# A change to a kernel

A Trainium2 kernel in raw Bass. Each change is traced through the code before it is run; then its result is given, and at the end why.

## The inputs

From the reference program:

~~~python
D_MODEL = 1024
BATCH = 1
SEQ = 1024
DEPTH = 1
DEC_BATCH = 1
DEC_SEQ = 64
PAST_LEN = 256
CHUNK = 64
N_META = 16
D_CONV = D_MODEL // 2
CONV_WIDTH = 3
RET_HEADS = 4
RET_HEAD_DIM = 128
D_RET = RET_HEADS * RET_HEAD_DIM
D_MIX = D_CONV + D_RET
D_FF = 4 * D_MODEL
ROPE_BASE = 10000.0
NORM_EPS = 1e-6
GN_EPS = 1e-5
D_IN = 3 * D_CONV + 4 * D_RET
IN_SPLITS = (D_CONV, 2 * D_CONV, 3 * D_CONV, 3 * D_CONV + D_RET, 3 * D_CONV + 2 * D_RET, 3 * D_CONV + 3 * D_RET)
kernel_name = "hymba_shortconv_retnet_stream_step"
_drawn_inputs = setup_inputs
def setup_inputs(seed: int = 0) -> dict:
    key = jax.random.key(seed)
    ks = jax.random.split(key, 14)
    f32 = jnp.float32
    return {
        "x_prompt": jax.random.normal(ks[0], (BATCH, SEQ, D_MODEL), f32),
        "x_sample": jax.random.normal(ks[1], (DEC_BATCH, DEC_SEQ, D_MODEL), f32),
        "state_conv": jax.random.normal(ks[2], (DEPTH, DEC_BATCH, CONV_WIDTH - 1, D_CONV), f32),
        "state_ret": 0.5 * jax.random.normal(ks[3], (DEPTH, DEC_BATCH, RET_HEADS, RET_HEAD_DIM, RET_HEAD_DIM), f32),
        "meta_tokens": jax.random.normal(ks[4], (N_META, D_MODEL), f32),
        "norm_mix_w": 1.0 + 0.02 * jax.random.normal(ks[5], (DEPTH, D_MODEL), f32),
        "w_in": jax.random.normal(ks[6], (DEPTH, D_MODEL, D_IN), f32) * D_MODEL ** -0.5,
        "conv_w": jax.random.normal(ks[7], (DEPTH, CONV_WIDTH, D_CONV), f32) * CONV_WIDTH ** -0.5,
        "ret_gn_w": 1.0 + 0.02 * jax.random.normal(ks[8], (DEPTH, D_RET), f32),
        "w_out": jax.random.normal(ks[9], (DEPTH, D_MIX, D_MODEL), f32) * D_MIX ** -0.5,
        "norm_ffn_w": 1.0 + 0.02 * jax.random.normal(ks[10], (DEPTH, D_MODEL), f32),
        "w_up": jax.random.normal(ks[11], (DEPTH, D_MODEL, D_FF), f32) * D_MODEL ** -0.5,
        "w_down": jax.random.normal(ks[12], (DEPTH, D_FF, D_MODEL), f32) * D_FF ** -0.5,
        "norm_final_w": 1.0 + 0.02 * jax.random.normal(ks[13], (D_MODEL,), f32),
    }
def setup_inputs(seed=0):
    import zlib
    import numpy as np
    out = dict(_drawn_inputs(seed))
    spreads = {}
    factors = {'ret_gn_w': 21.857, 'norm_ffn_w': 10.561, 'norm_final_w': 20.413, 'state_conv': 5.04}
    for name, (base, spread) in spreads.items():
        noise = np.random.default_rng([zlib.crc32(name.encode()), seed]).standard_normal(out[name].shape)
        drawn = base * np.exp(spread * noise) if base else spread * noise
        out[name] = __import__('jax').numpy.asarray(drawn.astype(out[name].dtype))
    for name, factor in factors.items():
        out[name] = (out[name] * factor).astype(out[name].dtype)
    return out
~~~

## The kernel

This version passes the check below. Parts that the changes do not touch are left out, as marked.

~~~python
from contextlib import ExitStack
import numpy as np
import concourse.bass as bass
from concourse import mybir
F32 = mybir.dt.float32
F32R = mybir.dt.float32r
ALU = mybir.AluOpType
ACT = mybir.ActivationFunctionType
P = 128
D = 1024
SEQ = 1024
SAMPLE = 64
PAST = 256
META = 16
DC = 512
HEADS = 4
HD = 128
FF = 4 * D
# ... lines 19 to 21 left out
KT = D // P
TX = META + SEQ + SAMPLE
TY = SEQ + SAMPLE
TP = TY + SAMPLE
TILES = (TY + P - 1) // P
# ... lines 27 to 33 left out
CONV = [(0, SEQ, META - 2), (SEQ, SAMPLE, META + SEQ)]
# ... lines 35 to 41 left out
STEPS = ["kC", "UC", "kA", "UA", "sC", "sA", "oC", "oA", "kB", "UB", "tC", "tA", "sB", "oB", "tB"]
# ... lines 43 to 69 left out
COPIES = [(P6, 0), (P6, 1), (P6, 2), (P6, 3), (P3, 0), (P3, 1), (P3, 2), (P3, 3)]
NPROD = 30
NDVE, NCOPY = len(DVE_ADDS), len(COPIES)
# ... lines 73 to 79 stand in the diff
    half = HD // 2
    inv = (np.float32(10000.0) ** (-np.arange(half, dtype=np.float32) / np.float32(half))).astype(np.float32)
    pos = np.concatenate([np.arange(SEQ), np.arange(SAMPLE) + PAST, np.array(META_AT) - META]).astype(np.float32)
# ... lines 83 to 87 left out
    scale = HD ** -0.5
    for h in range(HEADS):
        lg = np.log(1.0 - 2.0 ** (-5.0 - h))
        head[h, :, :P] = np.where(j[None, :] >= j[:, None], np.exp(-(j[:, None] + 1) * lg), 0.0) * scale
        head[h, :, C_KDEC] = np.exp((P - 1 - j) * lg) * scale
        head[h, SAMPLE:SAMPLE + META, C_KMETA] = np.exp((META - 1 - np.array(META_AT)) * lg) * scale
        head[h, :SAMPLE, C_KSAMP] = np.exp((SAMPLE - 1 - j[:SAMPLE]) * lg) * scale
# ... lines 95 to 97 left out
        head[h, :, C_G64] = np.exp(SAMPLE * lg)
    return {"c_cos": cos, "c_sin": sin, "c_head": head.astype(np.float32), "c_ident": np.eye(P, dtype=np.float32)}
def build(nc, x_prompt, x_sample, state_conv, state_ret, meta_tokens, norm_mix_w, w_in, conv_w, ret_gn_w,
# ... lines 101 to 103 left out
    with ctx:
        base = (nc.sbuf_base + 31) // 32 * 32
        place = {"at": base}
        def region(size):
            at = place["at"]
            place["at"] = at + (size + 31) // 32 * 32
            return at
        def sb(name, shape, at, dt=F32):
            return nc.alloc_sbuf_tensor_at(name, shape, dt, offset=at)
        r1 = region(2 * KT * TX * 4)
        hn_hi = sb("hn_hi", [P, KT, TX], r1, F32R)
        hn_lo = sb("hn_lo", [P, KT, TX], r1 + KT * TX * 4, F32R)
        wo_hi = sb("wo_hi", [P, KT, D], r1, F32R)
        wo_lo = sb("wo_lo", [P, KT, D], r1 + KT * TX * 4, F32R)
# ... lines 118 to 130 left out
        f12 = sb("f12", [P, SAMPLE], at1)
# ... lines 132 to 134 left out
        tmp0 = sb("tmp0", [P, 512], at1)
        assert at1 + 2048 <= r1 + 2 * KT * TX * 4
        r2 = region(KT * (TP + TY) * 4)
        v_all = sb("v_all", [P, HEADS, TILES, HD], r2)
        xr = sb("xr", [P, 4, D], r2 + HEADS * TP * 4)
        wv_hi = sb("wv_hi", [P, KT, 512], r2 + KT * TP * 4, F32R)
        wv_lo = sb("wv_lo", [P, KT, 512], r2 + KT * TP * 4 + KT * 2048, F32R)
        wv_raw = sb("wv_raw", [P, KT, 512], r2 + KT * TP * 4 + KT * 2048)
        mid_hi = sb("mid_hi", [P, KT, TP], r2, F32R)
# ... lines 144 to 150 stand in the diff
        tmp3 = sb("tmp3", [P, 512], r_norm + 2048)
        kd = sb("kd", [P, 4, HD], r_norm)
        kdC = sb("kdC", [P, 2, HD], r_norm + 2048)
        s_in = sb("s_in", [P, HD], r_norm + 3072)
        s_new = sb("s_new", [P, HD], r_norm + 3584)
        ident = sb("ident", [P, P], region(512))
        bn = sb("bn", [P, 4, 6], region(96))
        mv = sb("mv", [P, 2], region(8))
        gs = sb("gs", [P, 3, 4], region(48))
        small = sb("small", [P, 4, 4], region(64))
        fin = sb("fin", [P, TILES, 4], region(TILES * 16))
        eps = sb("eps", [P, 1], region(4))
        r3 = place["at"]
        u = sb("u", [P, TX + 2], region((TX + 2) * 4))
        junk = sb("junk", [P, D], r3)
        y = sb("y", [P, TY], region(TY * 4))
        cos_t = sb("cos_t", [P, TX], region(TX * 4))
        sin_t = sb("sin_t", [P, TX], region(TX * 4))
        qT = sb("qT", [P, SEQ + P], region((SEQ + P) * 4))
        kT = sb("kT", [P, SEQ + P], region((SEQ + P) * 4))
        vg = sb("vg", [P, TY], region(TY * 4))
        sm = sb("sm", [P, 4, P], region(2048))
        on = sb("on", [P, 4, HD], region(2048))
        st = sb("st", [P, 5, HD], region(2560))
        smC = sb("smC", [P, P], region(512))
        onC = sb("onC", [P, HD], region(512))
        rot = sb("rot", [P, BLK], region(BLK * 4))
        hc = sb("hc", [P, NCONST], region(NCONST * 4))
        gnw = sb("gnw", [P, 1], region(4))
        cw = sb("cw", [P, 3], region(12))
        hist = sb("hist", [P, 2], region(8))
        end2 = place["at"]
        place["at"] = r3
        h = sb("h", [P, TILES, D], region(TILES * D * 4))
        r_hw = region(2 * D * 4)
        hw = sb("hw", [P, 2, D], r_hw)
        dr = sb("dr", [P, 2, 2, 512], r_hw)
        r_tmp1 = region(2048)
        tmp1 = sb("tmp1", [P, 512], r_tmp1)
# ... lines 190 to 193 left out
        ps = [ctx.enter_context(nc.psum_tensor(f"ps{n}", [P, 512], F32)) for n in range(8)]
        def T1(t):
            return (1, 4) if t == 2 else [(2, 5), (6, 7)][t % 2]
        RET = [6, 7]
        def sem(name):
            return ctx.enter_context(nc.semaphore(name))
# ... lines 200 to 262 left out
        prod_done = sem("prod_done")
# ... lines 264 to 267 left out
        fin_step = sem("fin_step")
        fin_sd = sem("fin_sd")
        fold_in = sem("fold_in")
        fold_done = sem("fold_done")
        fin_add = sem("fin_add")
        fin_rec = sem("fin_rec")
        y_scaled = sem("y_scaled")
# ... lines 275 to 281 stand in the diff
        w_up_t = w_up[0].rearrange("(k p) n -> p k n", p=P)
        w_out_t = w_out[0].rearrange("(k p) n -> p k n", p=P)
        w_down_t = w_down[0].rearrange("(k p) n -> p k n", p=P)
        meta_d, xp_d, xs_d = meta_tokens, x_prompt[0], x_sample[0]
        def x_rows(t):
            lo, hi = t * P, min((t + 1) * P, TX)
            out = []
            for src, a, b in ((xp_d, 0, SEQ), (xs_d, SEQ, TY), (meta_d[META - 2:META, :], TY, TY + 2), (meta_d[0:META - 2, :], TY + 2, TX)):
                s, e = max(lo, a), min(hi, b)
                if s < e:
                    out.append((src[s - a:e - a, :], s - lo, e - s))
            return out
        def rows(t):
            return min(P, TY - t * P)
# ... lines 296 to 335 left out
        def bank_of(p, q):
            return ps[(BANK1 if p in IN_BANK1 else BANK2)[q]]
# ... lines 338 to 348 left out
                    "S2": fr[:, 0, 512:1024], "f1": fr[:, 0, SEQ:TY], "f2": fr[:, 1, SEQ:TY], "f12": f12[:, :]}[name]
        DR = {"B11": 0, "B12": 1, "B21": 2, "B22": 3}
        def d_source(name):
# ... lines 352 to 357 stand in the diff
        @block.sync
        def _(sp):
            def load_x(t):
                if t >= 4:
                    sp.wait_ge(xt_done, t - 3)
                for src, at, n in x_rows(t):
                    sp.dma_start(xr[at:at + n, t % 4, :], src).then_inc(x_in[t % 4], 16)
            def load_in(i, n):
                off = UNITS[n // 2][1] + i * P
                s = n % 2
                sp.dma_start(raw[:, s, :].rearrange("p (k c) -> p k c", k=4),
# ... lines 369 to 390 left out
            sp.dma_start(normw[:, :], norm_mix_w[0:1, :].broadcast_to([P, D])).then_inc(row_in, 16)
# ... lines 392 to 410 left out
            def load_out(m):
# ... lines 412 to 415 left out
                sp.dma_start(raw[:, s, :], w_out_t[:, k, nh * 512:nh * 512 + 512]).then_inc(raw_in[s], 16)
# ... lines 417 to 422 left out
            sp.dma_start(normw[:, :], norm_ffn_w[0:1, :].broadcast_to([P, D])).then_inc(normw_in, 16)
# ... lines 424 to 430 left out
            sp.dma_start(h[0:SAMPLE, 8, :], xs_d).then_inc(h_rest_in, 16)
            sp.dma_start(h[:, 4:8, :], xp_d[4 * P:, :].rearrange("(t p) n -> p t n", p=P)).then_inc(h_rest_in, 16)
            def load_ffn(g, kind, a, half, n, extra):
# ... lines 434 to 436 left out
                sp.dma_start(raw[:, s, :].rearrange("p (k c) -> p k c", k=4),
                             w_up_t[:, 4 * half:4 * half + 4, bass.ds(col, P)]).then_inc(raw_in[s], 16)
            def load_down(g, first):
                if first:
                    sp.wait_ge(ht_done, TILES)
                else:
                    sp.wait_ge(d_ready, ND_PARTS * g)
                for k in range(2):
                    for nh in range(2):
                        src = w_down_t[:, bass.ds(g * 2 + k, 1), nh * 512:nh * 512 + 512].rearrange("p a c -> p (a c)")
                        sp.dma_start(dr[:, k, nh, :], src).then_inc(dr_in[2 * k + nh], 16)
# ... lines 448 to 462 left out
            sp.wait_ge(pool_add, NCOPY * G_LAST + 4)
            sp.dma_start(normw[:, :], norm_final_w.rearrange("(a n) -> a n", a=1).broadcast_to([P, D])).then_inc(normw_in, 16)
# ... lines 465 to 478 stand in the diff
                s = n % 2
                act.wait_ge(raw_in[s], 16 * (i * NU + n // 2 + 1))
# ... lines 481 to 484 left out
                act.activation(ws_hi[:, s], raw[:, s, :].rearrange("p (k c) -> p k c", k=4), ACT.Copy).then_inc(w_hi, 1)
            def root(t):
# ... lines 487 to 490 left out
                act.activation(junk[0:n, :], xr[0:n, t % 4, :], ACT.Square, accum_out=small[0:n, t % 4, 0:1]).then_inc(ss_ready, 1)
                act.wait_ge(ss_ready, t + 1)
                act.activation(small[0:n, t % 4, 1:2], small[0:n, t % 4, 0:1], ACT.Sqrt, scale=1.0 / D,
                               bias=eps[0:n, :]).then_inc(sd_ready, 1)
            def hi_parts(t):
                n = xrows(t)
                act.wait_ge(xt_done, t + 1)
                for b in range(2):
                    act.activation(hn_hi[:, 4 * b:4 * b + 4, t * P:t * P + n],
                                   ps[T1(t)[b]][:, 0:4 * n].rearrange("p (k c) -> p k c", k=4),
                                   ACT.Copy).then_inc(hn_hi_ready, 1)
            def wv_hi_part(k):
                act.wait_ge(wv_in[k], 16)
                act.activation(wv_hi[:, k, :], wv_raw[:, k, :], ACT.Copy).then_inc(wv_hi_ready, 1)
            def take_v(t):
# ... lines 506 to 509 left out
                act.activation(v_all[0:n, :, t, :], ps[t % 2 * 3][0:n, :].rearrange("p (a c) -> p a c", a=HEADS),
                               ACT.Copy).then_inc(v_taken, 1)
            act.wait_ge(eps_ready, 1)
            act.activation(small[:, 3, 3:4], eps[:, :], ACT.Sqrt)
# ... lines 514 to 540 left out
            def take_unit(i, uname, j):
# ... lines 542 to 544 left out
                bank = ps[set_of(un) + j]
                if j == 0:
                    act.wait_ge(proj_dve, NX + i * 12)
                if uname == "g":
                    act.activation(vg[:, col:col + n], bank[:, 0:n], ACT.Silu).then_inc(proj_act, 1)
                elif j < 2:
                    act.activation(u[:, META + col:META + col + n], bank[:, 0:n], ACT.Copy).then_inc(proj_act, 1)
                else:
# ... lines 553 to 555 left out
                    act.activation(u[:, META - 2:META], bank[:, m + SAMPLE:n], ACT.Copy).then_inc(proj_act, 1)
            def take_step(i, name):
                bank = ps[RET[STEPS.index(name) % 2]]
                if name in BY_ACT:
                    act.wait_ge(ret_done, i * NS + n_step(name))
                if name == "kC":
                    act.wait_ge(head_in, 16 * 5 * (i + 1))
                    act.activation(kdC[SAMPLE:SAMPLE + META, 0, :], bank[SAMPLE:SAMPLE + META, 0:HD], ACT.Copy,
                                   scale=hc[SAMPLE:SAMPLE + META, C_KMETA:C_KMETA + 1])
                    act.activation(kdC[0:SAMPLE, 1, :], bank[0:SAMPLE, 0:HD], ACT.Copy,
                                   scale=hc[0:SAMPLE, C_KSAMP:C_KSAMP + 1]).then_inc(ret_act, 1)
                elif name in ("kA", "kB"):
                    act.activation(kd[:, :, :], bank[:, :].rearrange("p (c e) -> p c e", c=4), ACT.Copy,
                                   scale=hc[:, C_KDEC:C_KDEC + 1]).then_inc(ret_act, 1)
                elif name in ("oC", "oA", "oB"):
                    w, n = (1, SAMPLE) if name == "oC" else (4, P)
                    act.wait_ge(var_ready, i * 3 + ["oC", "oA", "oB"].index(name) + 1)
                    act.activation(small[0:n, 1, 0:w], small[0:n, 0, 0:w], ACT.Sqrt).then_inc(gsd_ready, 1)
                elif name in ("tC", "tA", "tB"):
                    act.wait_ge(ret_dve, i * len(BY_DVE) + n_dve(name))
                    col, n = {"tC": (SEQ, SAMPLE), "tA": (0, 512), "tB": (512, 512)}[name]
                    src = onC[:, 0:SAMPLE] if name == "tC" else on[:, :, :].rearrange("p c e -> p (c e)")
                    act.activation(mid_hi[:, bass.ds(i + 4, 1), col:col + n].rearrange("p a c -> p (a c)"), src, ACT.Copy).then_inc(mix_hi_ready, 1)
            def tap0(i):
                act.wait_ge(proj_dve, NX + i * 12 + 9)
                act.wait_ge(head_in, 16 * 5 * (i + 1))
                act.activation(u[:, META + SEQ:META + SEQ + 2], hist[:, :], ACT.Copy).then_inc(act_step, 1)
# ... lines 583 to 586 left out
            def conv_hi(i, j):
                act.wait_ge(proj_dve, NX + i * 12 + 9 + j + 1)
                col, n = CGQ[j]
                act.activation(mid_hi[:, bass.ds(i, 1), col:col + n].rearrange("p a c -> p (a c)"),
                               y[:, col:col + n], ACT.Copy).then_inc(mix_hi_ready, 1)
            def split_out(m):
                s, before = raw_slot(H_OUT + m)
                act.wait_ge(raw_in[s], 16 * (before + 1))
                act.activation(wo_hi[:, m // 2, m % 2 * 512:m % 2 * 512 + 512], raw[:, s, :], ACT.Copy).then_inc(w_hi, 1)
# ... lines 596 to 624 left out
            def ht_hi(p):
# ... lines 626 to 628 left out
                for b in range(2):
                    act.activation(mid_hi[:, 4 * b:4 * b + 4, t * P:t * P + n],
                                   ps[HT_PAIRS[p % 2][b]][:, 0:4 * n].rearrange("p (k c) -> p k c", k=4),
                                   ACT.Copy).then_inc(ht_hi_ready, 1)
            def rms(p):
                t = OUT_TILES[p]
                n = rows(t)
                for nh in range(2):
# ... lines 637 to 639 left out
                    act.activation(tmp0[0:n, :], h[0:n, t, nh * 512:nh * 512 + 512], ACT.Square,
                                   accum_out=fin[0:n, t, nh:nh + 1]).then_inc(ms2_ready, 1)
                act.wait_ge(ms2_ready, 3 * p + 1)
                act.activation(fin[0:n, t, 2:3], fin[0:n, t, 0:1], ACT.Identity, scale=1.0 / D, bias=eps[0:n, :]).then_inc(ms2_ready, 1)
                act.wait_ge(ms2_ready, 3 * p + 3)
                act.activation(fin[0:n, t, 3:4], fin[0:n, t, 1:2], ACT.Sqrt, scale=1.0 / D, bias=fin[0:n, t, 2:3]).then_inc(sd2_ready, 1)
            def split_ffn(g, kind, a, half):
# ... lines 647 to 649 left out
                act.activation(ws_hi[:, half], raw[:, s, :].rearrange("p (k c) -> p k c", k=4), ACT.Copy).then_inc(w_hi, 1)
# ... lines 651 to 663 left out
            def d_hi(g, name):
# ... lines 665 to 668 left out
                act.activation(do_hi[:, d_slot(name), :], d_source(name), ACT.Copy).then_inc(d_hi_ready, 1)
            def relu(g, a, j):
                col, w = CGY[j]
                act.wait_ge(up_done, 6 * g + 3 * a + UP_ORDER[a].index(j) + 1)
                act.activation(fr[:, a, col:col + w], ps[a * 3 + j][:, 0:w], ACT.Relu).then_inc(relu_done, 1)
            def square(g, a, j):
                col, w = CGY[j]
                act.wait_ge(relu_done, 6 * g + 3 * a + UP_ORDER[a].index(j) + 1)
                act.activation(fr[:, a, col:col + w], fr[:, a, col:col + w], ACT.Square).then_inc(fr_ready, 1)
            def f_hi(g, name):
# ... lines 679 to 683 left out
                dst = sf[:, ["f1", "f2", "f12"].index(name), 0:SAMPLE] if name in ("f1", "f2", "f12") else fo_hi[:, f_slot(name), :]
                act.activation(dst, f_source(name), ACT.Copy).then_inc(f_hi_ready, 1)
            def copy_out(g, p, q):
                k = COPIES.index((p, q))
                act.wait_ge(prod_done, NPROD * g + n_prod(p, q))
                act.wait_ge(pool_add, NCOPY * g + k + 1)
                act.activation(tmp(k), bank_of(p, q)[:, :], ACT.Copy).then_inc(act_copy, 1)
# ... lines 691 to 696 left out
            def group(g, first):
                act.wait_ge(prod_done, NPROD * g + 1)
# ... lines 699 to 740 left out
                act.activation(sf[:, 3, :], sf[:, 0, :].bitcast(F32), ACT.Copy, scale=-1.0).then_inc(neg_ready, 1)
# ... lines 742 to 753 left out
                group(g, False)
            def fold(nh):
                act.activation([tmp0, tmp1][nh][0:SAMPLE, :], h[SAMPLE:P, TILES - 1, nh * 512:nh * 512 + 512],
                               ACT.Copy).then_inc(fold_in, 1)
# ... lines 758 to 783 stand in the diff
                d_hi(g, "B21")
                act.wait_ge(pool_add, NCOPY * g + 4)
                act.wait_ge(samp_add, 2 * g)
# ... lines 787 to 807 left out
                relu(g, 1, 2)
                square(g, 1, 2)
                f_hi(g, "f2")
# ... lines 811 to 819 stand in the diff
            chain = {"n": 0, "base": 0}
            def link(ins):
                chain["n"] += 1
                ins.then_inc(dve_step, 1)
                dve.wait_ge(dve_step, chain["n"] + chain["base"])
            def mean_square(src, n, slot):
                dve.bn_stats(bn[0:n, 0, :], src[:, 0:512])
                link(dve.bn_stats(bn[0:n, 1, :], src[:, 512:1024]))
                link(dve.bn_aggr(mv[0:n, :], bn[0:n, 0:2, :]))
                link(dve.scalar_tensor_tensor(small[0:n, slot, 0:1], mv[0:n, 0:1], mv[0:n, 0:1], mv[0:n, 1:2], ALU.mult, ALU.add))
                return dve.tensor_scalar(small[0:n, slot, 0:1], small[0:n, slot, 0:1], EPS, None, ALU.add)
            def split_in(i, n):
                dve.wait_ge(w_hi, i * HALVES + n + 1)
                s = n % 2
                dve.tensor_tensor(ws_lo[:, s], raw[:, s, :].rearrange("p (k c) -> p k c", k=4),
                                  ws_hi[:, s].bitcast(F32), ALU.subtract).then_inc(w_split, 1)
            dve.sem_inc(proj_dve, NX)
            dve.sem_inc(prod_done, 1)
# ... lines 838 to 842 left out
            dve.memset(eps[:, :], EPS).then_inc(eps_ready, 1)
            dve.memset(on[:, :, :], 0.0).then_inc(warm_ready, 1)
            def normed(t):
                n = xrows(t)
                dve.wait_ge(sd_ready, t + 1)
                link(dve.reciprocal(small[0:n, t % 4, 2:3], small[0:n, t % 4, 1:2]))
                dve.scalar_tensor_tensor(xr[0:n, t % 4, :], xr[0:n, t % 4, :], small[0:n, t % 4, 2:3], normw[0:n, :],
                                         ALU.mult, ALU.mult).then_inc(xn_ready, 1)
            def lo_parts(t):
                n = xrows(t)
                for b in range(2):
                    dve.wait_ge(hn_hi_ready, 2 * t + b + 1)
                    sl = (slice(None), slice(4 * b, 4 * b + 4), slice(t * P, t * P + n))
                    last = dve.tensor_tensor(hn_lo[sl], ps[T1(t)[b]][:, 0:4 * n].rearrange("p (k c) -> p k c", k=4),
                                             hn_hi[sl].bitcast(F32), ALU.subtract)
# ... lines 858 to 861 left out
            link(dve.memset(onC[:, :], 0.0))
            names = [x[0] for x in UNITS]
            def rotary(dst, bank, col, n, at, before):
                dve.tensor_tensor(dst[:, at:at + n], bank[:, 0:n], cos_t[:, col:col + n], ALU.mult)
                dve.wait_ge(proj_dve, before)
                dve.tensor_tensor(rot[0:64, 0:n], bank[64:128, 0:n], sin_t[0:64, col:col + n], ALU.mult)
                link(dve.tensor_tensor(rot[64:128, 0:n], bank[0:64, 0:n], sin_t[64:128, col:col + n], ALU.mult))
                return dve.tensor_tensor(dst[:, at:at + n], dst[:, at:at + n], rot[:, 0:n], ALU.add)
# ... lines 870 to 894 left out
            def take_unit(i, uname, j):
                un = names.index(uname)
                dve.wait_ge(proj_done, i * 3 * NU + 3 * un + j + 1)
                bank = ps[set_of(un) + j]
                col, n = UNITS[un][2][j]
                if uname == "k":
                    rotary(kT, bank, col, n, col, NX + i * 12 + j).then_inc(proj_dve, 1)
                elif uname == "q":
                    rotary(qT, bank, col, n, col, NX + i * 12 + 3 + j).then_inc(proj_dve, 1)
                elif uname == "c":
                    dve.wait_ge(proj_act, i * 6 + 3 + j + 1)
                    m = min(n, SEQ - col)
                    ins = dve.tensor_tensor(u[:, META + col:META + col + m], bank[:, 0:m], u[:, META + col:META + col + m], ALU.mult)
                    if m < n:
                        dve.tensor_tensor(u[:, META + SEQ + 2:TX + 2], bank[:, m:m + SAMPLE], u[:, META + SEQ + 2:TX + 2], ALU.mult)
                        ins = dve.tensor_tensor(u[:, META - 2:META], bank[:, m + SAMPLE:n], u[:, META - 2:META], ALU.mult)
                    ins.then_inc(proj_dve, 1)
                else:
                    a = col
                    dve.tensor_tensor(y[:, a:a + n], bank[:, 0:n], y[:, a:a + n], ALU.mult).then_inc(proj_dve, 1)
# ... lines 915 to 920 left out
            def conv(i):
# ... lines 922 to 924 left out
                for tap in (1, 2):
                    for a, w, s in CONV:
                        ins = dve.scalar_tensor_tensor(y[:, a:a + w], u[:, s + tap:s + tap + w], cw[:, tap:tap + 1],
                                                       y[:, a:a + w], ALU.mult, ALU.add)
                    link(ins)
            def take_step(i, name):
                bank = ps[RET[STEPS.index(name) % 2]]
                dve.wait_ge(ret_done, i * NS + n_step(name))
                if name == "UC":
# ... lines 934 to 936 left out
                    dve.scalar_tensor_tensor(s_new[:, :], s_in[:, :], hc[:, C_G64:C_G64 + 1], bank[:, HD:2 * HD],
                                             ALU.mult, ALU.add).then_inc(ret_dve, 1)
                elif name in ("UA", "UB"):
# ... lines 940 to 942 left out
                    for c in range(c0, c0 + 4):
                        ins = dve.scalar_tensor_tensor(st[:, (c + 1) % 5, :], st[:, c % 5, :], hc[:, C_G128:C_G128 + 1],
# ... lines 945 to 948 left out
                elif name == "sC":
                    dve.tensor_tensor(smC[0:SAMPLE, 0:SAMPLE], bank[0:SAMPLE, 0:SAMPLE], hc[0:SAMPLE, 0:SAMPLE], ALU.mult).then_inc(ret_dve, 1)
                elif name in ("sA", "sB"):
                    mask = hc[:, 0:P].rearrange("p (a j) -> p a j", a=1).broadcast_to([P, 4, P])
                    dve.tensor_tensor(sm[:, :, :], bank[:, :].rearrange("p (c j) -> p c j", c=4), mask, ALU.mult).then_inc(ret_dve, 1)
                elif name in ("oC", "oA", "oB"):
# ... lines 955 to 971 left out
                    for c in range(w):
                        dst = onC[0:n, :] if name == "oC" else on[:, c, :]
# ... lines 974 to 976 left out
                elif name in ("tC", "tA", "tB"):
# ... lines 978 to 980 left out
                    dve.scalar_tensor_tensor(og, bank[:, 0:n], gnw[:, 0:1], vg[:, col:col + n],
                                             ALU.mult, ALU.mult).then_inc(ret_dve, 1)
                    dve.wait_ge(mix_hi_ready, i * 6 + MIX_PARTS.index(name) + 1)
                    dst, at = (mid_hi, TY) if name == "tC" else (mid_lo, col)
                    mix_lo(i + 4, dst, at, og, col, n).then_inc(mix_ready, 1)
            def split_out(m):
                dve.wait_ge(w_hi, H_OUT + m + 1)
                s, _ = raw_slot(H_OUT + m)
                sl = (slice(None), m // 2, slice(m % 2 * 512, m % 2 * 512 + 512))
                dve.tensor_tensor(wo_lo[sl], raw[:, s, :], wo_hi[sl].bitcast(F32), ALU.subtract).then_inc(w_split, 1)
# ... lines 991 to 1017 left out
            def residual(p):
# ... lines 1019 to 1030 left out
                for nh in range(2):
                    sl = slice(nh * 512, nh * 512 + 512)
                    ins = dve.tensor_tensor(h[0:n, t, sl], ps[pair[nh]][0:n, :], h[0:n, t, sl], ALU.add)
                    if t == TILES - 1:
                        link(ins)
                        ins = dve.tensor_tensor(h[0:n, t, sl], ps[pair[nh]][n:2 * n, :], h[0:n, t, sl], ALU.add)
                    ins.then_inc(out_taken, 1)
            def normed_ffn(p):
# ... lines 1039 to 1046 left out
                dve.scalar_tensor_tensor(hw[0:n, p % 2, :], h[0:n, t, :], fin[0:n, t, 0:1], normw[0:n, :],
                                         ALU.mult, ALU.mult).then_inc(hw_ready, 1)
            def ht_lo(p):
                t = OUT_TILES[p]
                n = rows(t)
                for b in range(2):
                    dve.wait_ge(ht_hi_ready, 2 * p + b + 1)
                    sl = (slice(None), slice(4 * b, 4 * b + 4), slice(t * P, t * P + n))
# ... lines 1055 to 1087 left out
            def f_low(g, name, parts):
                dve.wait_ge(f_hi_ready, NF_PARTS * g + parts.index(name) + 1)
                if name in ("f1", "f2", "f12"):
                    i = ["f1", "f2", "f12"].index(name)
                    dve.tensor_tensor(sf[:, i, SAMPLE:P], f_source(name), sf[:, i, 0:SAMPLE].bitcast(F32),
# ... lines 1093 to 1096 left out
            def add(g, p, q):
                dve.wait_ge(prod_done, NPROD * g + n_prod(p, q))
# ... lines 1099 to 1102 left out
            def sample_add(g, nh):
                dve.wait_ge(prod_done, NPROD * g + N_SAMPLE + nh)
                dve.tensor_tensor(h[:, TILES - 1, nh * 512:nh * 512 + 512], ps[SAMPLE_BANKS[nh]][:, :],
                                  h[:, TILES - 1, nh * 512:nh * 512 + 512], ALU.add).then_inc(samp_add, 1)
            def group(g):
# ... lines 1108 to 1152 left out
                add(g, P4, 1)
                split_ffn(g, "next", 0, 1)
                add(g, P4, 2)
# ... lines 1156 to 1185 stand in the diff
                split_ffn(g, "up", 1, 1)
                d_low(g, "B21", D_END)
                d_low(g, "B12", D_END)
                d_low(g, "B22", D_END)
                for nh in range(2):
                    sl = slice(nh * 512, nh * 512 + 512)
                    dve.wait_ge(fold_in, nh + 1)
                    dve.wait_ge(samp_add, 2 * g)
                    dve.tensor_tensor(h[0:SAMPLE, TILES - 1, sl], [tmp0, tmp1][nh][0:SAMPLE, :], h[0:SAMPLE, TILES - 1, sl],
# ... lines 1195 to 1197 left out
                f_low(g, "f1", F_HI_END)
                f_low(g, "A12", F_HI_END)
                f_low(g, "f2", F_HI_END)
# ... lines 1201 to 1211 stand in the diff
            def add(g, p, q):
                k = COPIES.index((p, q))
                pool.wait_ge(act_copy, NCOPY * g + k + 1)
# ... lines 1215 to 1217 left out
            def group(g):
                pool.wait_ge(prod_done, NPROD * g + 1)
# ... lines 1220 to 1242 left out
            pool.memset(v_all[:, :, TILES - 1, :], 0.0)
# ... lines 1244 to 1251 left out
            pool.wait_ge(ht_ready, TILES)
            with pool.Fori(0, G_LAST) as g:
                group(g)
            pool.wait_ge(normw_in, 32)
# ... lines 1256 to 1262 stand in the diff
            def passes(out, a_hi, a_lo, b_hi, b_lo, start, stop, again=False):
                pe.matmul(out, a_hi, b_hi, start=start, stop=False, skip_group_check=again)
                pe.matmul(out, a_hi, b_lo, start=False, stop=False, skip_group_check=again)
# ... lines 1266 to 1269 left out
            def transposed_x(t):
# ... lines 1271 to 1274 left out
                for k in range(KT):
                    last = pe.transpose(ps[T1(t)[k // 4]][:, k % 4 * n:k % 4 * n + n],
                                        xr[0:n, t % 4, k * P:(k + 1) * P], ident[0:n, 0:n])
                last.then_inc(xt_done, 1)
            def keep_warm(times):
                for n in range(times):
                    pe.matmul(ps[0][:, :], on[:, 0, :], on[:, :, :].rearrange("p c e -> p (c e)"), start=True, stop=True)
            def v_part(t, ks):
                n = xrows(t)
                out = ps[t % 2 * 3][0:n, :]
# ... lines 1285 to 1382 left out
            def iteration(i):
                for un in range(NU):
                    groups = UNITS[un][2]
                    for half in range(2):
                        n = 2 * un + half
                        pe.wait_ge(w_split, i * HALVES + n + 1)
                        for j, (col, w) in enumerate(groups):
                            if half == 0:
                                bank_free(i, un, j)
                            out = ps[set_of(un) + j][:, 0:w]
# ... lines 1393 to 1407 left out
            def out_part(p, i, k):
                t = OUT_TILES[p]
                for nh in range(2):
                    sl = slice(nh * 512, nh * 512 + 512)
                    out = ps[OUT_PAIRS[p][nh]][:, :]
                    if t == TILES - 1:
                        last = passes_sample(out, mid_hi[:, k, SEQ:TP], wo_hi[:, i, sl],
                                             wo_lo[:, i, sl], start=i == 0, stop=i == KT - 1)
                    else:
                        last = passes(out, mid_hi[:, k, t * P:t * P + P], mid_lo[:, k, t * P:t * P + P],
                                      wo_hi[:, i, sl], wo_lo[:, i, sl], start=i == 0, stop=i == KT - 1)
                if i == KT - 1:
                    last.then_inc(out_done, 1)
            def transposed(p):
                n = rows(OUT_TILES[p])
# ... lines 1423 to 1427 left out
                for k in range(KT):
                    last = pe.transpose(ps[HT_PAIRS[p % 2][k // 4]][:, k % 4 * n:k % 4 * n + n],
                                        hw[0:n, p % 2, k * P:(k + 1) * P], ident[0:n, 0:n])
# ... lines 1431 to 1439 left out
            for p in range(TRIO, TILES):
# ... lines 1441 to 1444 left out
                for i, k in enumerate(KORDER):
# ... lines 1446 to 1448 left out
                    elif p == 3 and i == 7:
                        transposed(1)
                    elif p == 4 and i == 5:
# ... lines 1452 to 1458 stand in the diff
                    order = [(half, j) for half in range(2) for j in UP_ORDER[a]]
                    if first and a == 0:
                        order = [(0, 0), (0, 1), (1, 0), (1, 1), (0, 2), (1, 2)]
                    for half, j in order:
# ... lines 1463 to 1473 left out
                        out = ps[a * 3 + j][:, 0:w]
# ... lines 1475 to 1483 left out
                        if first and a == 0 and (half, j) == (1, 0):
                            transposed(TILES - 1)
            def product(g, p, q, first):
# ... lines 1487 to 1512 left out
                passes(bank_of(p, q)[:, :], fo_hi[:, p, at:at + P], fo_lo[:, p, at:at + P], do_hi[:, p, :], do_lo[:, p, :],
                       start=p in FRESH, stop=True, again=p not in FRESH).then_inc(prod_done, 1)
            def sample(g):
# ... lines 1516 to 1518 left out
                for nh in range(2):
# ... lines 1520 to 1523 left out
                    for x, (i, name) in enumerate(pairs[nh]):
                        last = passes_sample(ps[SAMPLE_BANKS[nh]][:, :], sf[:, i, :], do_hi[:, D_OF[name], :],
                                             do_lo[:, D_OF[name], :], start=x == 0, stop=x == 1)
                    last.then_inc(prod_done, 1)
# ... lines 1528 to 1533 left out
            def final_tile(g, p, t):
# ... lines 1535 to 1540 left out
                elif p >= 4:
                    pe.wait_ge(y_low, p - 3)
                    pe.wait_ge(y_scaled, p - 3)
                parts = [("f1", "f2")] if t == TILES - 1 else [("A11", "A12") if t < 4 else ("A21", "A22")]
                for nh in range(2):
# ... lines 1546 to 1558 left out
                    last.then_inc(prod_done, 1)
# ... lines 1560 to 1581 left out
~~~

## The check

Each version is built for the chip and then run in the instruction-level simulator with its race detector on. The run must end, and the outputs must be finite and agree with the reference within bounds. A version can fail by a data race, a semaphore race, a deadlock, NaN or inf, wrong values, a read of memory that it has not written, or a refusal by the build. The simulator fills memory that was never written with NaN and refuses most reads of bytes that still belong to an earlier tile.

## Change 1, to the kernel above

~~~diff
--- before.py
+++ after.py
@@ -73,7 +73,7 @@
 SUMS = ["T1", "T3", "T2", "T4"]
 FIN = [0, 1, 2, 3, 8, 4, 5, 6, 7]
 FIN_PAIRS = [(6, 7), (0, 1), (2, 3), (4, 5)]
-FIN_POOL = 7
+FIN_POOL = 8
 UP_ORDER = [[0, 1, 2], [0, 1, 2]]
 C_MASK, C_KDEC, C_KMETA, C_KSAMP, C_C, C_C2, C_G128, C_G64, NCONST = 0, 128, 129, 130, 131, 132, 133, 134, 135
 def constants():
@@ -144,7 +144,9 @@
         mid_lo = sb("mid_lo", [P, KT, TY], r2 + KT * TP * 4, F32R)
         ws_hi = sb("ws_hi", [P, 2, 4, P], region(4096), F32R)
         ws_lo = sb("ws_lo", [P, 2, 4, P], region(4096), F32R)
-        raw = sb("raw", [P, 4, 512], region(8192))
+        r_raw = region(8192)
+        raw = sb("raw", [P, 4, 512], r_raw)
+        y_more = sb("y_more", [P, 2, D], r_raw)
         r_norm = region(4096)
         normw = sb("normw", [P, D], r_norm)
         tmp2 = sb("tmp2", [P, 512], r_norm)
@@ -275,7 +277,9 @@
         y_low = sem("y_low")
         y_high = sem("y_high")
         y_pool = sem("y_pool")
-        y_out = [sem("y_out0"), sem("y_out1")]
+        y_out = [sem(f"y_out{n}") for n in range(4)]
+        fin_sum = sem("fin_sum")
+        fin_weighted = sem("fin_weighted")
         dve_step = sem("dve_step")
         NX = 12
         w_in_t = w_in[0].rearrange("(k p) n -> p k n", p=P)
@@ -352,6 +356,9 @@
             return dr[:, DR[name] // 2, DR[name] % 2, :] if name in DR else do_raw[:, D_OF[name], :]
         def tmp(k):
             return [tmp0, tmp1, tmp2, tmp3][k % 4][:, :]
+        def y_buf(p, n, sl):
+            return (hw if p % 4 < 2 else y_more)[0:n, p % 2, sl]
+        LOW, HIGH = slice(0, 512), slice(512, 1024)
         def set_of(un):
             return (un + 1) % 2 * 3
         block = ctx.enter_context(nc.Block())
@@ -465,14 +472,14 @@
             for p, t in enumerate(FIN):
                 dst = y_prompt[0, t * P:(t + 1) * P, :] if t < SEQ // P else y_sample[0]
                 sp.wait_ge(y_low, p + 1)
-                sp.dma_start(dst[:, 0:512], hw[0:rows(t), p % 2, 0:512]).then_inc(y_out[p % 2], 16)
+                sp.dma_start(dst[:, 0:512], y_buf(p, rows(t), LOW)).then_inc(y_out[p % 4], 16)
                 if p < FIN_POOL:
                     sp.wait_ge(y_pool, p + 1)
                 else:
-                    sp.wait_ge(y_high, p - FIN_POOL + 1)
-                sp.dma_start(dst[:, 512:1024], hw[0:rows(t), p % 2, 512:1024]).then_inc(y_out[p % 2], 16)
-            sp.wait_ge(y_out[0], 32 * ((TILES + 1) // 2))
-            sp.wait_ge(y_out[1], 32 * (TILES // 2))
+                    sp.wait_ge(y_high, 1)
+                sp.dma_start(dst[:, 512:1024], y_buf(p, rows(t), HIGH)).then_inc(y_out[p % 4], 16)
+            for n in range(4):
+                sp.wait_ge(y_out[n], 32 * ((TILES + 3 - n) // 4))
         @block.scalar
         def _(act):
             def split_in(i, n):
@@ -758,26 +765,30 @@
             def fin_source(p, nh):
                 t = FIN[p]
                 return h[0:SAMPLE, t, nh * 512:nh * 512 + 512] if t == TILES - 1 else ps[FIN_PAIRS[p % 4][nh]][:, :]
+            def final_square(p, nh):
+                t = FIN[p]
+                n = rows(t)
+                act.wait_ge(fin_add, 2 * p + nh + 1)
+                if p:
+                    act.wait_ge(fin_step, 2 * p + nh - 1)
+                act.activation([tmp0, tmp1][nh][0:n, :], fin_source(p, nh), ACT.Square,
+                               accum_out=fin[0:n, t, nh:nh + 1]).then_inc(fin_step, 1)
             def final_root(p):
                 t = FIN[p]
                 n = rows(t)
-                act.wait_ge(fin_add, 2 * p + 1)
-                if p:
-                    act.wait_ge(fin_step, 3 * p)
-                act.activation(tmp0[0:n, :], fin_source(p, 0), ACT.Square, accum_out=fin[0:n, t, 0:1]).then_inc(fin_step, 1)
-                act.wait_ge(fin_step, 3 * p + 1)
-                act.activation(fin[0:n, t, 2:3], fin[0:n, t, 0:1], ACT.Identity, scale=1.0 / D, bias=eps[0:n, :]).then_inc(fin_step, 1)
-                act.wait_ge(fin_add, 2 * p + 2)
-                act.activation(tmp0[0:n, :], fin_source(p, 1), ACT.Square, accum_out=fin[0:n, t, 1:2]).then_inc(fin_step, 1)
-                act.wait_ge(fin_step, 3 * p + 3)
-                act.activation(fin[0:n, t, 3:4], fin[0:n, t, 1:2], ACT.Sqrt, scale=1.0 / D, bias=fin[0:n, t, 2:3]).then_inc(fin_sd, 1)
+                act.wait_ge(fin_sum, p + 1)
+                act.activation(fin[0:n, t, 3:4], fin[0:n, t, 2:3], ACT.Sqrt, scale=1.0 / D, bias=eps[0:n, :]).then_inc(fin_sd, 1)
             def final_scale(p):
                 t = FIN[p]
                 n = rows(t)
                 act.wait_ge(fin_rec, p + 1)
-                if p >= 2:
-                    act.wait_ge(y_out[p % 2], 32 * (p // 2))
-                act.activation(hw[0:n, p % 2, 512:1024], fin_source(p, 1), ACT.Copy, scale=fin[0:n, t, 0:1]).then_inc(y_scaled, 1)
+                if p < FIN_POOL:
+                    if p >= 4:
+                        act.wait_ge(y_out[p % 4], 32 * (p // 4))
+                    act.activation(y_buf(p, n, HIGH), fin_source(p, 1), ACT.Copy, scale=fin[0:n, t, 0:1]).then_inc(y_scaled, 1)
+                else:
+                    act.wait_ge(fin_weighted, 1)
+                    act.activation(y_buf(p, n, HIGH), y_buf(p, n, HIGH), ACT.Copy, scale=fin[0:n, t, 0:1]).then_inc(y_high, 1)
             def last_group(g):
                 act.wait_ge(prod_done, NPROD * g + 1)
                 d_hi(g, "B11")
@@ -811,9 +822,20 @@
                 f_hi(g, "A22")
                 act.wait_ge(fold_done, 2)
                 for p in range(TILES):
-                    final_root(p)
-                    if 1 <= p <= FIN_POOL:
+                    if p >= TILES - 2:
+                        final_root(p - 1)
+                        final_square(p, 0)
                         final_scale(p - 1)
+                        final_square(p, 1)
+                    else:
+                        final_square(p, 0)
+                        if p:
+                            final_root(p - 1)
+                        final_square(p, 1)
+                        if p:
+                            final_scale(p - 1)
+                final_root(TILES - 1)
+                final_scale(TILES - 1)
             last_group(G_LAST)
         @block.vector
         def _(dve):
@@ -1156,30 +1178,35 @@
                 sample_add(g, 1)
             with dve.Fori(0, G_LAST) as g:
                 group(g)
-            def final_add(g, p):
+            def final_add(g, p, nh):
                 t = FIN[p]
-                for nh in range(2):
-                    sl = slice(nh * 512, nh * 512 + 512)
-                    bank = ps[FIN_PAIRS[p % 4][nh]]
-                    dve.wait_ge(prod_done, NPROD * g + 2 * p + nh + 2)
-                    if t == TILES - 1:
-                        link(dve.tensor_tensor(h[0:SAMPLE, t, sl], bank[0:SAMPLE, :], h[0:SAMPLE, t, sl], ALU.add))
-                        dve.tensor_tensor(h[0:SAMPLE, t, sl], bank[SAMPLE:P, :], h[0:SAMPLE, t, sl], ALU.add).then_inc(fin_add, 1)
-                    else:
-                        dve.tensor_tensor(bank[:, :], bank[:, :], h[:, t, sl], ALU.add).then_inc(fin_add, 1)
-            def final_norm(p):
+                sl = [LOW, HIGH][nh]
+                bank = ps[FIN_PAIRS[p % 4][nh]]
+                dve.wait_ge(prod_done, NPROD * g + 2 * p + nh + 2)
+                if t == TILES - 1:
+                    link(dve.tensor_tensor(h[0:SAMPLE, t, sl], bank[0:SAMPLE, :], h[0:SAMPLE, t, sl], ALU.add))
+                    dve.tensor_tensor(h[0:SAMPLE, t, sl], bank[SAMPLE:P, :], h[0:SAMPLE, t, sl], ALU.add).then_inc(fin_add, 1)
+                else:
+                    dve.tensor_tensor(bank[:, :], bank[:, :], h[:, t, sl], ALU.add).then_inc(fin_add, 1)
+            def final_sum(p):
+                t = FIN[p]
+                n = rows(t)
+                dve.wait_ge(fin_step, 2 * p + 2)
+                dve.tensor_tensor(fin[0:n, t, 2:3], fin[0:n, t, 0:1], fin[0:n, t, 1:2], ALU.add).then_inc(fin_sum, 1)
+            def final_reciprocal(p):
                 t = FIN[p]
                 n = rows(t)
                 dve.wait_ge(fin_sd, p + 1)
                 dve.reciprocal(fin[0:n, t, 0:1], fin[0:n, t, 3:4]).then_inc(fin_rec, 1)
+            def final_low(p):
+                t = FIN[p]
+                n = rows(t)
                 dve.wait_ge(fin_rec, p + 1)
-                if p >= 2:
-                    dve.wait_ge(y_out[p % 2], 32 * (p // 2))
-                for nh in range(1 if p < FIN_POOL else 2):
-                    sl = slice(nh * 512, nh * 512 + 512)
-                    src = h[0:n, t, sl] if t == TILES - 1 else ps[FIN_PAIRS[p % 4][nh]][:, :]
-                    dve.scalar_tensor_tensor(hw[0:n, p % 2, sl], src, fin[0:n, t, 0:1], normw[0:n, sl],
-                                             ALU.mult, ALU.mult).then_inc(y_high if nh else y_low, 1)
+                if p >= 4:
+                    dve.wait_ge(y_out[p % 4], 32 * (p // 4))
+                src = h[0:n, t, LOW] if t == TILES - 1 else ps[FIN_PAIRS[p % 4][0]][:, :]
+                dve.scalar_tensor_tensor(y_buf(p, n, LOW), src, fin[0:n, t, 0:1], normw[0:n, LOW],
+                                         ALU.mult, ALU.mult).then_inc(y_low, 1)
             def last_group(g):
                 d_low(g, "B11", D_END)
                 split_ffn(g, "up", 1, 0)
@@ -1201,11 +1228,24 @@
                 f_low(g, "A22", F_HI_END)
                 dve.wait_ge(fold_done, 2)
                 dve.wait_ge(normw_in, 32)
-                for p in range(TILES):
-                    final_add(g, p)
+                for p in range(TILES - 1):
+                    final_add(g, p, 0)
+                    final_add(g, p, 1)
                     if p >= 1:
-                        final_norm(p - 1)
-                final_norm(TILES - 1)
+                        final_reciprocal(p - 1)
+                        final_low(p - 1)
+                    final_sum(p)
+                p = TILES - 1
+                final_add(g, p, 0)
+                final_reciprocal(p - 1)
+                final_low(p - 1)
+                final_add(g, p, 1)
+                dve.wait_ge(y_out[p % 4], 32 * (p // 4))
+                dve.wait_ge(fin_add, 2 * TILES)
+                dve.tensor_tensor(y_buf(p, P, HIGH), ps[FIN_PAIRS[p % 4][1]][:, :], normw[:, HIGH], ALU.mult).then_inc(fin_weighted, 1)
+                final_sum(p)
+                final_reciprocal(p)
+                final_low(p)
             last_group(G_LAST)
         @block.gpsimd
         def _(pool):
@@ -1256,7 +1296,7 @@
             for p in range(FIN_POOL):
                 n = rows(FIN[p])
                 pool.wait_ge(y_scaled, p + 1)
-                pool.tensor_tensor(hw[0:n, p % 2, 512:1024], hw[0:n, p % 2, 512:1024], normw[0:n, 512:1024],
+                pool.tensor_tensor(y_buf(p, n, HIGH), y_buf(p, n, HIGH), normw[0:n, HIGH],
                                    ALU.mult).then_inc(y_pool, 1)
         @block.tensor
         def _(pe):
@@ -1452,7 +1492,7 @@
                         transposed(2)
                     elif p == 4 and i == 7:
                         transposed(3)
-                    elif p > 4 and i == 5:
+                    elif p > 4 and i == (6 if p == 5 else 5):
                         transposed(p - 1)
             def up(g, first):
                 for a in range(2):
~~~

### Trace

1. The hunks, in order.
- `FIN_POOL` goes from 7 to 8: GpSimd weights the high half for p=0..7.
- `y_more` [P,2,D] fp32 is placed at `r_raw`, 8192 bytes, the same bytes as `raw`.
- `y_out` becomes four semaphores; `fin_sum` and `fin_weighted` are new.
- `y_buf(p)` picks hw0, hw1, y_more0, y_more1 for p%4 = 0..3.
- SP stores from `y_buf` on `y_out[p%4]` and waits `y_high` 1 for p=8.
- ACT: `final_root` splits into `final_square` (tmp0, tmp1, `fin_step` twice a tile) and a Sqrt; `final_scale` gains a p=8 branch; new order.
- DVE: `final_add` per half, `final_sum`, `final_reciprocal`, `final_low`; new order and a weighted write for p=8.
- Pool uses `y_buf`.
- PE: `transposed(4)` at p=5 moves from i=5 to i=6.

2. Counts. TY=1088, TILES=9, FIN[8]=7, FIN[4]=8 (64 rows). `y_out[0]` gets p=0,4,8 (96), the others two tiles each (64). The end waits are 32·((12−n)//4) = 96, 64, 64, 64, which agree. `fin_add` reaches 18, `fin_step` 18, `fin_sum`, `fin_sd`, `fin_rec` 9, `y_low` 9, `y_scaled` and `y_pool` 8, `y_high` 1. Each semaphore has one incrementing engine. Can a `y_out` wait be met by a later tile's store? Tile 4's stores need `y_low` 5, which follows `dve.wait_ge(y_out[0], 32)`, so 32 is tile 0's pair alone; 64 likewise precedes `y_low` 9.

3. Deadlock. DVE order: add0,add0', sum0, add1,add1', rec0, low0, sum1, ... ACT: sq(0,0), sq(0,1), sq(1,0), root0, sq(1,1), scale0, ... sum0 needs `fin_step` 2, given by the first two squares. rec0 needs root0, which needs `fin_add` 3 and `fin_sum` 1, both earlier on DVE. sum1 needs `fin_step` 4 from sq(1,1), which needs `fin_add` 4. For p=7: root6 needs `fin_sum` 7 (trip 6), sq(7,0) needs `fin_add` 15, scale6 needs `fin_rec` 7, issued after add7' with root6 already done. PE's tile p waits `y_low` and `y_scaled` ≥ p−3, given in trip p−3. For p=8: add8, rec7 (root7 needs `fin_sum` 8), low7, add8', weighted, sum8 needs `fin_step` 18; ACT's scale7 needs `fin_rec` 8, then sq(8,1) needs `fin_add` 18. scale8 needs `fin_rec` 9 and `fin_weighted` 1. No cycle forms.

4. `fin` columns. Squares write columns 0,1; sum waits `fin_step` 2p+2; root waits `fin_sum`; the reciprocal overwrites column 0 after `fin_sd`, which follows the sum's read. The value is sqrt((s0+s1)/D+eps), equal to the old two-step form. tmp0 reuse: sq(p,0) waits `fin_step` 2p−1, which is sq(p−1,0); sq(p,1) waits 2p, which is sq(p−1,1). tmp1 is newly written by sq(0,1); its earlier reader, the fold add, is behind `act.wait_ge(fold_done, 2)`.

5. PSUM, same bank, two engines. The Trainium skill, PSUM — Partial Sum Buffer, states that two engines in one bank and quadrant collide, reads against reads included. For p<8, p=4 apart (its tile is summed in `h`): DVE writes bank nh, ACT's square follows `fin_add`; low(p) reads bank 0 after `fin_rec` p+1, which descends from `fin_step` 2p+2; ACT's scale reads bank 1 while DVE's low reads bank 0. The pairs of neighbouring tiles differ.

6. The p=8 weighted write. FIN_PAIRS[0][1] = ps[7]. DVE runs `dve.wait_ge(y_out[0], 64)`, `dve.wait_ge(fin_add, 18)`, then `tensor_tensor(y_buf(8,P,HIGH), ps[7][:, :], normw[:, HIGH])`, reading all 128 partitions of ps[7]. ACT's `final_square(8, 1)` waits `fin_add` 18 and `fin_step` 16, then reads `fin_source(8,1)` = ps[7][:, :]. Is either ordered after the other? DVE waits `fin_step` 18 only in `final_sum(8)`, after the weighted instruction. ACT waits `fin_weighted` only in `final_scale(8)`, after the square. Both are released by the same `fin_add` increment. In the old code DVE's read of bank 1 came after `fin_rec`, hence after the square; the move dropped that order. So ScalarE and VectorE read ps[7] with nothing between them: a bank collision by the rule in step 5. Both accesses are reads, so the data in the bank are not disturbed, and the Trainium skill does not say whether the simulator's detector reports read against read.

7. `y_more` over `raw`. First writes: low(2) on DVE, scale(2) on ACT, to y_more0 (raw slots 0,1); p=3 to y_more1 (slots 2,3). Each half is written under `y_more` before Pool or SP reads it, via `y_scaled`, `y_low`, `y_pool`. Earlier users of `raw`: DMA loads, ACT `split_in`, `split_out` and `split_ffn` reads, DVE lo subtracts, ending with `split_ffn(g, "up", 1, 1)`. DVE's low(2) follows `fin_rec` 3, descending from ACT's root2, which ACT issues after its splits, and from PE products that need the last split. ACT's scale(2) waits `fin_rec` 3, an increment of a DVE instruction issued after DVE's last `raw` read; the PSUM page calls the ScalarE and VectorE queues strict FIFO, and the PE chain through `w_split` also carries the order. The lines that map `raw_slot` and any other name at these bytes are left out.

8. Slot reuse. p=4 reuses hw0: both ACT and DVE wait `y_out[0]` 32. p=6 waits `y_out[2]` 32. p=8's weighted write waits 64, covering tile 4's stores and, through `y_pool` 5, Pool's write. ACT's in-place scale8 waits `fin_weighted`; SP waits `y_high` 1. The old waits for p=2,3 are gone, but those tiles now use fresh slots. PE's reuse of a pair for p=8 waits `y_low`, `y_scaled` 5; tile 4 reads its banks only in the adds, which precede both.

9. Operands. The weighted op has one PSUM input and one SBUF input, fp32 output in SBUF. `final_sum` has two SBUF inputs from partition 0. Pool touches SBUF only. No space is added. The Sqrt with bias `eps[0:n, :]` is a per-partition pointer operand in SBUF.

10. The moved transpose. `transposed(4)` is issued one K step later inside `out_part(5)`; p=6 still issues `transposed(5)` at i=5, so the order of transposes holds. Its waits, and whether the residual that frees banks depends on it, sit in lines left out. A later issue within the same tile still precedes `out_done` for p=5.

11. Weighing. Counts, deadlock, values and SBUF reuse close on printed lines. The one open place is ps[7] in the last tile, read by ACT's square and DVE's weighted multiply on the same `fin_add` 18 release, unordered on every schedule. The check lists a PSUM bank conflict among its races, so the forecast is a race there; should read-against-read go unreported, the version would pass.

Verdict before the run: it fails with a data race (chance of passing: 42 in 100).

### Result

The version failed with a data race.

~~~text
PsumBankConflict: PSUM bank conflict (core 0): Activation READ(ps7) and the earlier DVE READ(ps7) both use PSUM bank 7, partitions 0-31, and nothing orders them: the earlier instruction is DVE instruction #1340 and engine Activation is only synchronized with DVE instructions through #1339.
Prior Instruction I-2802 : DVE TensorTensor wait:S[fin_add]>=18 out=[dt.float32@hw_107_set+512:[[2048, 128], [1, 512]]] in=[dt.float32@ps7_set:[[512, 128], [1, 512]], dt.float32@normw_74_set+512:[[1024, 128], [1, 512]]] op=AluOpType.mult  update:S[fin_weighted]++1
Current Instruction I-1482 : ACT Activation wait:S[fin_step]>=16 out=[dt.float32@tmp1_109_set:[[512, 128], [1, 512]], dt.float32@fin_86_set+29:[[36, 128], [1, 1]]] in=[dt.float32@ps7_set:[[512, 128], [1, 512]], 0, 1, 0] func=ActivationFunctionType.Square  update:S[fin_step]++1
~~~

## Trying a fix

Step 6 found this fault: I-2802, the DVE multiply waiting `fin_add` 18, and I-1482, the ACT Square waiting `fin_step` 16, both read ps7. The multiply needs `fin_step` 18 first; placing it after `final_sum(p)` reuses that wait and leaves the square and sum undelayed.

~~~diff
--- before.py
+++ after.py
@@ -1241,8 +1241,8 @@
                 final_low(p - 1)
                 final_add(g, p, 1)
+                final_sum(p)
                 dve.wait_ge(y_out[p % 4], 32 * (p // 4))
                 dve.wait_ge(fin_add, 2 * TILES)
                 dve.tensor_tensor(y_buf(p, P, HIGH), ps[FIN_PAIRS[p % 4][1]][:, :], normw[:, HIGH], ALU.mult).then_inc(fin_weighted, 1)
-                final_sum(p)
                 final_reciprocal(p)
                 final_low(p)
~~~

`final_sum(8)` waits `fin_step` 18, the increment of the square that reads ps7, so the multiply behind it on DVE is ordered after that read. No count or address changes. `final_root(8)` needs only `fin_sum` 9, and `final_scale(8)` still gets `fin_rec` 9 and `fin_weighted` 1, so no cycle forms. The remaining risk is a fault after this point that the stop hid, such as the stores from `y_buf`; the printed waits cover them. Chance of passing: 92 in 100.

The patched version passed the check.

The run confirms that, with the multiply behind `final_sum(p)` and its `fin_step` 18 wait, the whole version passes; the patched version was not run on a chip. The patch cures the fault. It gives up the overlap of the weighted multiply with ACT's last Square, which both read the same bank; the multiply may still run beside `final_root(8)`. Making `final_square(8, 1)` wait for `fin_weighted` 1 would be another place (not run).

## Why change 1 failed

The deciding rule comes from the Trainium skill, PSUM — Partial Sum Buffer: two engines in one bank and quadrant collide, reads against reads included. In the kernel before the change DVE's read of this bank stood behind `fin_rec`, which descends from the Square. A chip could be harmed too (not run): that page reports status 1004 and mostly wrong data for colliding readers, and one `fin_add` increment releases both reads unless DVE's `y_out[0]` wait or ACT's earlier work, such as `final_scale(7)`, ends later.

The trace in hindsight. The forecast was right. Step 6 decided it, and the result settles the doubt of steps 6 and 11: read against read is reported.

Step 11 is false twice: the check's list names a data race and a semaphore race but no PSUM bank conflict, and neither SBUF reuse nor the absence of a deadlock closed on printed lines, since steps 7 and 10 themselves name lines left out. For the same reason ps[7] was not the one open place.

Steps 7 and 10 rested on left-out lines (`raw_slot`, the waits of `transposed`); the patched version keeps that code and passed. The trace named no second fault, and the run showed none.

To carry over. When a read of a PSUM bank is moved earlier on one engine, list every other engine's access to that bank and check that a semaphore orders each pair. A wait of both readers on the same producer's increment does not order them with each other; on two engines, in one bank and quadrant, they can collide.
